# A change to a kernel

A Trainium2 kernel in Tile. Each change is traced through the code before it is run; then its result is given, and at the end why.

## The inputs

From the reference program:

~~~python
D_MODEL = 1024
BATCH = 1
SEQ = 1024
DEPTH = 1
CTX_LEN = 256
GRID_W = 64
HEAD_DIM = 64
GQA_HEADS = 8
GQA_KV_HEADS = 2
GQA_GROUP = GQA_HEADS // GQA_KV_HEADS
DIFF_HEADS = 4
DIFF_V_DIM = 2 * HEAD_DIM
MIX_WIDTH = GQA_HEADS * HEAD_DIM + DIFF_HEADS * DIFF_V_DIM
A_Q_COLS = GQA_HEADS * HEAD_DIM
A_KV_COLS = GQA_KV_HEADS * HEAD_DIM
B_QK_COLS = DIFF_HEADS * 2 * HEAD_DIM
B_V_COLS = DIFF_HEADS * DIFF_V_DIM
QKV_COLS = A_Q_COLS + 2 * A_KV_COLS + 2 * B_QK_COLS + B_V_COLS
Q_BLOCK = 128
ROPE_THETA = 10000.0
N_EXPERTS = 32
TOP_K = 4
D_FF = D_MODEL
SWIGLU_ALPHA = 1.702
SWIGLU_LIMIT = 7.0
EXPERT_BLOCK = 128
N_MOD = 6
EPS = 1e-6
kernel_name = 'hybrid_gqa_diffattn_moe_dit_layer'
_drawn_inputs = setup_inputs
def setup_inputs(seed: int = 0) -> dict:
    key = jax.random.key(seed)
    ks = jax.random.split(key, 21)
    f32 = jnp.float32
    nrm = lambda k, shape, s: jax.random.normal(k, shape, f32) * s
    return {
        'x': nrm(ks[0], (BATCH, SEQ, D_MODEL), 1.0),
        'c': nrm(ks[1], (BATCH, D_MODEL), 1.0),
        'ctx': nrm(ks[2], (BATCH, CTX_LEN, D_MODEL), 1.0),
        'c_ctx': nrm(ks[3], (D_MODEL,), 1.0),
        'w_ada': nrm(ks[4], (DEPTH, D_MODEL, N_MOD * D_MODEL), 0.5 * D_MODEL ** -0.5),
        'b_ada': nrm(ks[5], (DEPTH, N_MOD * D_MODEL), 0.02),
        'g_attn': 1.0 + nrm(ks[6], (DEPTH, D_MODEL), 0.05),
        'w_qkv': nrm(ks[7], (DEPTH, D_MODEL, QKV_COLS), D_MODEL ** -0.5),
        'gqa_q_norm': 1.0 + nrm(ks[8], (DEPTH, HEAD_DIM), 0.05),
        'gqa_k_norm': 1.0 + nrm(ks[9], (DEPTH, HEAD_DIM), 0.05),
        'diff_lambda': nrm(ks[10], (DEPTH, 4, HEAD_DIM), 0.1),
        'diff_subln': 1.0 + nrm(ks[11], (DEPTH, DIFF_V_DIM), 0.05),
        'w_o': nrm(ks[12], (DEPTH, MIX_WIDTH, D_MODEL), MIX_WIDTH ** -0.5),
        'g_ffn': 1.0 + nrm(ks[13], (DEPTH, D_MODEL), 0.05),
        'w_router': nrm(ks[14], (DEPTH, D_MODEL, N_EXPERTS), D_MODEL ** -0.5),
        'b_router': nrm(ks[15], (DEPTH, N_EXPERTS), 0.01),
        'w_in': nrm(ks[16], (DEPTH, N_EXPERTS, D_MODEL, 2 * D_FF), D_MODEL ** -0.5),
        'b_in': nrm(ks[17], (DEPTH, N_EXPERTS, 2 * D_FF), 0.02),
        'w_out': nrm(ks[18], (DEPTH, N_EXPERTS, D_FF, D_MODEL), D_FF ** -0.5),
        'b_out': nrm(ks[19], (DEPTH, N_EXPERTS, D_MODEL), 0.02),
        'g_final': 1.0 + nrm(ks[20], (D_MODEL,), 0.05),
    }
def setup_inputs(seed=0):
    import zlib
    import numpy as np
    out = dict(_drawn_inputs(seed))
    spreads = {}
    factors = {'g_attn': 5.981,
     'gqa_q_norm': 8.0,
     'gqa_k_norm': 8.0,
     'diff_lambda': 3.655,
     'diff_subln': 3.831,
     'b_router': 21.079,
     'b_in': 23.407,
     'b_out': 29.661,
     'g_ffn': 3.292}
    for name, (base, spread) in spreads.items():
        noise = np.random.default_rng([zlib.crc32(name.encode()), seed]).standard_normal(out[name].shape)
        drawn = base * np.exp(spread * noise) if base else spread * noise
        out[name] = __import__('jax').numpy.asarray(drawn.astype(out[name].dtype))
    for name, factor in factors.items():
        out[name] = (out[name] * factor).astype(out[name].dtype)
    return out
~~~

## The kernel

This version passes the check below. Parts that the changes do not touch are left out, as marked.

~~~python
import math
from contextlib import ExitStack
import concourse.bass as bass
import concourse.tile as tile
from concourse import mybir
from concourse.bass import ds
from concourse._compat import with_exitstack
F32 = mybir.dt.float32
F32R = mybir.dt.float32r
BF = mybir.dt.bfloat16
I32 = mybir.dt.int32
U32 = mybir.dt.uint32
AF = mybir.ActivationFunctionType
OP = mybir.AluOpType
AX = mybir.AxisListType
PSUM = bass.MemoryType.PSUM
DRAM = bass.MemoryType.DRAM
D = 1024
# ... lines 19 to 35 left out
class K:
    def __init__(self, ctx, tc, I, out, dbg):
        self.ctx, self.tc, self.nc, self.I, self.out, self.dbg = ctx, tc, tc.nc, I, out, dbg
    def pool(self, name, bufs=1, space=None, ctx=None):
        kw = {"space": space} if space is not None else {}
        return (ctx or self.ctx).enter_context(self.tc.tile_pool(name=name, bufs=bufs, **kw))
    def rsqrt(self, ss, n, scale, tag, eng=None, eps=EPS):
        v, p = eng or self.nc.vector, self.small
        m = p.tile([128, n], F32, name="rs_m", tag=f"{tag}m", bufs=2)
        v.tensor_scalar(m, ss, scale, eps, op0=OP.mult, op1=OP.add)
        y = p.tile([128, n], F32, name="rs_y", tag=f"{tag}y", bufs=2)
        t = p.tile([128, n], F32, name="rs_t", tag=f"{tag}t", bufs=2)
        v.tensor_scalar(y.bitcast(I32), m.bitcast(I32), -0.5, float(0x5F3759DF), op0=OP.mult, op1=OP.add)
        v.tensor_scalar(m, m, -0.5, None, op0=OP.mult)
        for _ in range(3):
# ... lines 51 to 55 left out
            if v is self.nc.gpsimd:
                v.tensor_scalar(t, t, 1.5, None, op0=OP.add)
                v.tensor_tensor(y, y, t, op=OP.mult)
            else:
                v.scalar_tensor_tensor(y, t, 1.5, y, op0=OP.add, op1=OP.mult)
# ... lines 61 to 70 left out
        nc, I = self.nc, self.I
# ... lines 72 to 89 left out
    def stage_a(self):
        nc, I, tc = self.nc, self.I, self.tc
        with ExitStack() as ctx:
            sp = self.pool("a1", ctx=ctx)
            ps = self.pool("aps", space=PSUM, ctx=ctx)
            cols = sp.tile([32, 128], F32, name="cols")
            for i, n in enumerate(("c", "c_ctx", "g_attn")):
# ... lines 97 to 110 left out
            pc = ps.tile([128, 512], F32, name="g", tag="g", bufs=3)
# ... lines 112 to 127 left out
            def to_cols(t):
                with self.ahead('cols'):
                    pt = ps.tile([128, 8, 128], F32, name="t2", tag="t2", bufs=2)
# ... lines 131 to 149 left out
            def ada_steps(b):
                p = ps.tile([128, 512], F32, name="ga", tag="ga", bufs=1)
# ... lines 152 to 155 left out
                def step(k):
# ... lines 157 to 163 left out
                    if k == 6:
                        ba.append(bias_rows(b))
# ... lines 166 to 169 left out
            for k in range(8):
                A0[k]()
                if k in (4, 6, 7):
                    t = (4, 6, 7).index(k)
# ... lines 174 to 178 left out
            def wload(ci, ks):
                with self.ahead(('w', ci)):
                    kind, c0, n, _ = chunks[ci]
                    res = []
                    for k in ks:
# ... lines 184 to 190 left out
                        res.append((wh[:, :n], wl[:, :n]))
# ... lines 192 to 196 left out
            p = ps.tile([128, 4, 128], F32, name="g", tag="g", bufs=3)
            for i in range(4):
                nc.tensor.transpose(p[:, i, :], modr[0][:, 128 * i:128 * i + 128], self.ident)
            A = sp.tile([128, 2, 2, 4], F32, name="A")
            B = sp.tile([128, 2, 2, 4], F32, name="B")
            gcol = cc[:, 16:24].rearrange("p (a b) -> p a b", a=2)
            for s in range(2):
                for j in range(2):
                    nc.vector.tensor_copy(B[:, s, j, :], p[:, :, 32 * j + s])
                    nc.vector.scalar_tensor_tensor(A[:, s, j, :], p[:, :, 32 * (j + 2) + s], 1.0, gcol[:, j, :],
                                                   op0=OP.add, op1=OP.mult)
            A = A.rearrange("p s j i -> p s (j i)")
            B = B.rearrange("p s j i -> p s (j i)")
            hh, hl = {}, {}
            def modulate(t):
                with self.ahead('mod'):
                    s = 0 if t < 8 else 1
                    for k in range(8):
                        if k in (0,2,4,5,7,):
                            nc.vector.tensor_scalar(xT[t][:, k, :], xT[t][:, k, :], A[:, s, k:k + 1],
                                                    B[:, s, k:k + 1], op0=OP.mult, op1=OP.add)
                        else:
                            nc.scalar.activation(xT[t][:, k, :], xT[t][:, k, :], AF.Identity, bias=B[:, s, k:k + 1],
                                                 scale=A[:, s, k:k + 1])
# ... lines 221 to 228 left out
            for i, n in enumerate(("gqa_q_norm", "gqa_k_norm")):
                nc.sync.dma_start(gb[:, i, :], bcast_row(I[n], 0, 64))
            gt = {}
            for i, n in enumerate(("q", "k")):
# ... lines 233 to 258 left out
            def rms_heads(src, nh):
# ... lines 260 to 262 left out
                nc.vector.tensor_reduce(r[:, :nh], s2[:, :nh * 64].rearrange("p (h d) -> p h d", d=64),
                                        axis=AX.X, op=OP.add)
                return self.rsqrt(r[:, :nh], nh, 1.0 / 64, f"rh{nh}")
            def bank():
                return ps.tile([128, 8, 128], F32, name="t2", tag="t2", bufs=2)
# ... lines 268 to 271 left out
            def finish(kind, t, p):
                with self.ahead(('fin', kind)):
# ... lines 274 to 281 left out
                    elif kind == "kava":
# ... lines 283 to 296 left out
                        later.append((step + 3, prep))
# ... lines 298 to 303 left out
                    elif kind == "qa":
# ... lines 305 to 308 left out
                        if t == 0:
# ... lines 310 to 313 left out
                            later.append((step + 3, prep))
                        else:
                            store(self.qd[t * 128:t * 128 + 128, :512], o)
            def gemm(ci, t, W):
                n = chunks[ci][2]
                p = ps.tile([128, 512], F32, name="g", tag="g", bufs=3)
# ... lines 320 to 325 left out
            def ada_sum(b, h, k):
# ... lines 327 to 330 left out
                else:
                    nc.vector.scalar_tensor_tensor(sums[b, h], w, sT[:, k, 0:1], sums[b, h], op0=OP.mult, op1=OP.add)
            def ada_row(b, h):
                if h == 0:
                    mp[b] = ps.tile([128, 512], F32, name="ga", tag="ga", bufs=1)
# ... lines 336 to 340 left out
            for b in (1, 2):
                for h in range(2):
                    for k in range(8):
                        extra.append(lambda b=b, h=h, k=k: ada_sum(b, h, k))
# ... lines 345 to 349 left out
            for ci, (kind, _, _, tiles) in enumerate(chunks):
                nxt = []
                for i, t in enumerate(tiles):
# ... lines 353 to 363 left out
                    while later and later[0][0] <= step:
                        later.pop(0)[1]()
                    if kind in ("qb", "vb"):
                        for _ in range(2):
                            if extra:
                                extra.pop(0)()
                                if len(extra) % 8 == 0:
                                    n = 3 - len(extra) // 8
                                    later.append((step + 1, lambda n=n: ada_row(1 + n // 2, n % 2)))
# ... lines 373 to 380 left out
            for _, f in later:
# ... lines 382 to 414 left out
    def stage_c(self):
        nc, I, tc = self.nc, self.I, self.tc
        with ExitStack() as ctx:
            sp = self.pool("c1", ctx=ctx)
            ps = self.pool("cps", space=PSUM, ctx=ctx)
# ... lines 420 to 422 left out
            def bank():
                return ps.tile([128, 4, 128], F32, name="T", tag="T", bufs=2)
# ... lines 425 to 440 left out
            dl = self.gt2[:, :256].rearrange("p (a d) -> p a d", a=4)
# ... lines 442 to 445 left out
            def scores(Q, kS, pairs):
                M = ps.tile([128, 2, 256], F32, name="SM", tag="SM", bufs=1)
                S = [ps.tile([128, 1024], F32, name=f"S{i}", tag=f"S{i}", bufs=1) for i in range(2)]
# ... lines 449 to 457 left out
            def smax(MS):
                M, S = MS
                mm = self.small.tile([128, 2], F32, name="mm", tag="mm", bufs=3)
                ms = [self.small.tile([128, 1], F32, name="m", tag="m", bufs=6) for _ in range(2)]
# ... lines 462 to 467 left out
            def expo(MS, i, m, l2=None):
                M, S = MS
                P = sp.tile([128, NKEY], F32, name="P", tag="P", bufs=4)
                add = l2 is None
                if add:
# ... lines 473 to 478 left out
                if not add:
                    return P
                nc.vector.tensor_tensor(l, l2[:, 0:1], l2[:, 1:2], op=OP.add)
                return P, l
            def qsteps(t):
                qs = sp.tile([128, 8, 2, 64], F32, name="qs", tag="qs", bufs=1)
                Qs[t] = sp.tile([128, 2, 8, 128], F32R, name="Q", tag="Q", bufs=2)
                f = self.qprep(qs, bank, Qs[t], qr.pop(t))
# ... lines 487 to 489 left out
            def ksteps(t):
                ks = sp.tile([128, 8, 2, 64], F32, name="ks", tag="ks", bufs=1)
                f = self.kprep(ks, bank, kSb, kbr.pop(t), 8, t * 128)
# ... lines 493 to 497 left out
            def probs(u, MS):
# ... lines 499 to 501 left out
                if u < 32:
                    l2 = sp.tile([128, 2, 2], F32, name="l4", tag="l4", bufs=4)
                    with self.ahead(('e0', True)):
                        A = expo(MS, 0, m[0], l2[:, 0, :])
                    with self.ahead(('e1', True)):
                        B = expo(MS, 1, m[1], l2[:, 1, :])
                        ls = sp.tile([128, 2], F32, name="ls", tag="ls", bufs=4)
                        nc.vector.tensor_tensor(ls, l2[:, :, 0], l2[:, :, 1], op=OP.add)
# ... lines 510 to 512 left out
                    SS[u] = (A, B)
                    return
                with self.ahead(('e0', False)):
                    A, lA = expo(MS, 0, m[0])
# ... lines 517 to 522 left out
                nc.vector.scalar_tensor_tensor(A[:, :640], B[:, :640], r, A[:, :640], op0=OP.mult, op1=OP.add)
                nc.vector.scalar_tensor_tensor(A[:, 640:], B[:, 640:], r, A[:, 640:], op0=OP.mult, op1=OP.add)
                SS[u] = (A,)
# ... lines 526 to 528 left out
            for u in range(U + 2):
                t, i = divmod(u, 4)
                tw, pw = [], []
                if 0 <= u - 2 < U:
                    t2, i2 = divmod(u - 2, 4)
                    pv = ps.tile([128, 2, 128], F32, name="pv", tag="pv", bufs=1)
# ... lines 535 to 552 left out
                def tp(g):
                    w = tw[4 * g:4 * g + 4]
                    if w:
                        p = bank()
                        for k, (P, j) in enumerate(w):
                            nc.tensor.transpose(p[:, k, :], P[:, 128 * j:128 * j + 128], self.ident)
                        nc.scalar.activation(PT[u - 1][:, 4 * g:4 * g + len(w), :], p[:, :len(w)], AF.Copy)
                if u < 34:
# ... lines 561 to 565 left out
                    if n:
                        fill.pop(0)()
                    for k in range(5):
                        with self.ahead(('sc', True)):
                            seg[k]()
                        fill.pop(0)()
# ... lines 572 to 607 left out
                if u == 0:
# ... lines 609 to 612 left out
                    nc.vector.tensor_reduce(l2, d4[:, :, 0, :], axis=AX.X, op=OP.add)
# ... lines 614 to 632 left out
        nc, I = self.nc, self.I
# ... lines 634 to 640 left out
    def norm(self, ot, sso, ml):
# ... lines 642 to 646 left out
        nc.gpsimd.tensor_tensor(e2, sso, e2, op=OP.add)
# ... lines 648 to 658 left out
    def stage_d(self):
        nc, I, tc = self.nc, self.I, self.tc
        with ExitStack() as ctx:
            sp = self.pool("d1", ctx=ctx)
            ps = self.pool("dps2", space=PSUM, ctx=ctx)
            gf = sp.tile([128, D], F32, name="gf", tag="xr", bufs=2)
            nc.sync.dma_start(gf, bcast_row(I["g_ffn"], 0, D))
            for j in range(2):
                self.wo.append(self.rt.tile([128, 2, D], F32, name="woc", tag="rout", bufs=2))
# ... lines 668 to 679 left out
            for k in range(8):
# ... lines 681 to 683 left out
                wo.append((wh, wl))
            nc.vector.scalar_tensor_tensor(a2, a2, 1.0, gf, op0=OP.add, op1=OP.mult)
# ... lines 686 to 722 left out
            def shift_logits():
# ... lines 724 to 726 left out
                p = ps.tile([128, 512], F32, name="lg", tag="lg", bufs=2)
# ... lines 728 to 733 left out
            def part_a(t):
# ... lines 735 to 742 left out
                p = ps.tile([128, 2, 512], F32, name="pj", tag="pj", bufs=2)
                parts = [slice(0, D)] if t < NT - 1 else [slice(0, 512), slice(512, D)]
                pf = p.rearrange("p a b -> p (a b)")
                for k, h in [(k, h) for k in range(8) for h in range(2)] if t < NT - 1 else \
                        [(k, h) for h in range(2) for k in range(8)]:
                    wh, wl = wo[k]
                    c = slice(512 * h, 512 * h + 512)
                    self.mm3(p[:, h, :], mh[:, k, :], ml[:, k, :], wh[:, c], wl[:, c], k == 0, k == 7)
                sums = []
                for c in parts:
                    nc.vector.tensor_mul(x1[:, c], pf[:, c], gt1[:, c])
                    nc.vector.tensor_add(x1[:, c], x1[:, c], xr[:, c])
                    sums.append(sp.tile([128, 1], F32, name="s2", tag="s2", bufs=4))
# ... lines 756 to 772 left out
            def main_lists(M4, pos, rec):
# ... lines 774 to 778 left out
                nc.vector.tensor_scalar(val[:, :, 0], d, -1.0, float(-SEQ), op0=OP.mult, op1=OP.add)
# ... lines 780 to 782 left out
                p = ps.tile([128, 512], F32, name="lg", tag="lg", bufs=2)
# ... lines 784 to 786 left out
                def group(c):
# ... lines 788 to 791 left out
                    nc.vector.tensor_copy((self.im, self.gm)[c], p[:, 32 * c:32 * c + 32])
# ... lines 793 to 797 left out
                late.append(group)
# ... lines 799 to 801 left out
            def part_b(t):
                h2, rs = H2.pop(t)
                pt = ps.tile([128, 8, 128], F32, name="pt", tag="pt", bufs=1)
# ... lines 805 to 808 left out
                pl = ps.tile([128, 512], F32, name="lg", tag="lg", bufs=2)
# ... lines 810 to 814 left out
                else:
                    nc.vector.scalar_tensor_tensor(lg, pl[:, :32], rs, cb, op0=OP.mult, op1=OP.add)
# ... lines 817 to 835 left out
                with nc.allow_low_precision("sum of one-hots: exact"):
                    nc.vector.tensor_reduce(Ms, M4.rearrange("p k e -> p e k"), axis=AX.X, op=OP.add)
                pr = ps.tile([128, 512], F32, name="lg", tag="lg", bufs=2)
# ... lines 839 to 843 left out
                nc.vector.tensor_reduce(pos, Mp, axis=AX.X, op=OP.add)
# ... lines 845 to 847 left out
                nc.vector.scalar_tensor_tensor(idx, ixf, float(SLOTS), pos, op0=OP.mult, op1=OP.add)
                nc.vector.tensor_add(cum, cum, Ms)
                for k in range(4):
# ... lines 851 to 857 left out
                    scat.append(i)
            for t in range(NT):
# ... lines 860 to 862 left out
                if t == NT - 1:
                    early.append(early_lists())
                    for k in range(2, 2 + 4):
                        w = self.ri.tile([128, 2048], F32, name="rin", tag="rin", bufs=8)
                        nc.sync.dma_start(w, rows(I["w_in"], k * 128 * 2048, 128, 2048))
                        self.first.append(w)
                if t == 3:
                    shift_logits()
                if t == 2:
                    p = ps.tile([128, 8, 128], F32, name="pt", tag="pt", bufs=1)
# ... lines 873 to 876 left out
                if t == 5:
                    self.first = []
                    for k in range(2):
                        w = self.rt.tile([128, 2 * D], F32, name="rin0", tag="rout", bufs=2)
                        nc.sync.dma_start(w, rows(I["w_in"], k * 128 * 2048, 128, 2048))
                        self.first.append(w)
            ctx.enter_context(tc.manual_schedule())
            part_b(NT - 1)
            pc = ps.tile([128, 512], F32, name="lg", tag="lg", bufs=2)
# ... lines 886 to 892 left out
            nc.vector.tensor_reduce(nb[:, 0:1], gtm, axis=AX.X, op=OP.add)
# ... lines 894 to 905 left out
            nc.vector.tensor_scalar(ob[:, 32:64], ob[:, 32:64], 128.0, 192.0, op0=OP.mult, op1=OP.add)
            nc.vector.tensor_scalar(ob[:, 0:32], ob[:, 0:32], 31.0, None, op0=OP.min)
            nc.vector.scalar_tensor_tensor(ob[:, 0:32], ob[:, 0:32], float(SLOTS), ob[:, 32:64], op0=OP.mult, op1=OP.add)
            nc.vector.tensor_scalar(self.orow, ob[:, 0:32], float(32 * SLOTS - 128), None, op0=OP.min)
            nc.vector.tensor_copy(self.on, ob[:, 64:65])
            late[0](1)
    def biases(self, sp):
        nc, I = self.nc, self.I
        self.mod_row(self.gt2, 5)
        for h in range(4):
            q = slice(32 * h, 32 * h + 32)
            nc.gpsimd.tensor_copy(self.gt2l[q, :], self.gt2[q, 256 * h:256 * h + 256])
        bi, bo = I["b_in"], I["b_out"]
        nc.vector.memset(self.selm.bitcast(F32), 0.0)
        for c in range(2):
            raw = sp.tile([128, 768], F32, name="braw", tag="x1", bufs=2)
            for h in range(2):
                nc.sync.dma_start(raw[32 * h:32 * h + 32, :], rows(bi, 768 * c, 32, 768, 2048))
                q = slice(64 + 32 * h, 96 + 32 * h)
                if c == 0:
                    nc.sync.dma_start(raw[q, :512], rows(bi, 1536, 32, 512, 2048))
                    nc.sync.dma_start(raw[q, 512:], rows(bo, 0, 32, 256, 1024))
                else:
                    nc.sync.dma_start(raw[q, :], rows(bo, 256, 32, 768, 1024))
            b = self.bias[:, 768 * c:768 * c + 768]
            nc.scalar.activation(b, raw, AF.Copy)
            for h in (1, 3):
                q = slice(32 * h, 32 * h + 32)
                nc.vector.tensor_sub(b[q, :], raw[q, :], b[q, :].bitcast(F32))
        for h in range(4):
            q = slice(32 * h, 32 * h + 32)
            nc.vector.tensor_copy(self.selm[q, h // 2, :], self.ident[q, q])
    def stage_e(self):
        nc, I, tc = self.nc, self.I, self.tc
        ep = self.ep
        win, wout = I["w_in"], I["w_out"]
        NE = 32
        with ExitStack() as ctx:
            sp = self.pool("e1", ctx=ctx)
            ps = self.pool("eps", space=PSUM, ctx=ctx)
            ctx.enter_context(tc.manual_schedule())
# ... lines 947 to 953 stand in the diff
                    return sp.tile([128, 2048], F32, name="rin", tag="rinx", bufs=1)
                return self.ri.tile([128, 2048], F32, name="rin", tag="rin", bufs=8)
            def load_in(e, ks=range(8), eng=nc.sync):
                RAW_IN.setdefault(e, list(self.first) if e == 0 else [])
                for k in ks:
                    w = rin()
                    eng.dma_start(w, rows(win, (e * 1024 + k * 128) * 2048, 128, 2048))
                    RAW_IN[e].append(w)
            def load_out(e, cs=range(4), eng=nc.sync):
                R = RAW_OUT.setdefault(e, [None] * 4)
                for c in cs:
                    if e == NE - 1:
                        w = rin()
                    else:
                        w = (self.rt if c < 2 else sp).tile([128, 2048], F32, name="rout", tag="rout", bufs=2)
                    eng.dma_start(w.rearrange("p (k n) -> p k n", k=2),
# ... lines 970 to 978 stand in the diff
                    nc.gpsimd.indirect_dma_start(
                        out=xg, out_offset=None, in_=self.h2d[:, :],
                        in_offset=bass.IndirectOffsetOnAxis(ap=self.im[:, e:e + 1], axis=0))
                XG[e] = [xg]
            def gather_left(e):
                xl = sp.tile([128, 2, 256], F32, name="xgl", tag="xgl", bufs=1)
                for u in range(2):
                    nc.gpsimd.indirect_dma_start(
                        out=xl[:, u, :], out_offset=None, in_=self.h2d.rearrange("t (j d) -> (t j) d", j=4),
                        in_offset=bass.IndirectOffsetOnAxis(ap=self.il[:, u, e:e + 1], axis=0))
                XG[e].append(xl)
            def left_lists():
                LL = sp.tile([32, 64, 2], F32, name="LL", tag="xc", bufs=1)
                nc.sync.dma_start(LL, self.lst.rearrange("(e s) c -> e s c", e=32)[:, 128:192, :])
                jc = sp.tile([128, 1], F32, name="jc")
                for j in range(4):
                    nc.vector.memset(jc[32 * j:32 * j + 32, :], float(j))
                cp = sp.tile([32, 4, 128], F32, name="cp", tag="lnl", bufs=1)
                for u in range(2):
                    for c in range(2):
                        nc.vector.tensor_copy(cp[:, 2 * u + c, :].rearrange("p (j s) -> p j s", j=4),
                                              LL[:, None, 32 * u:32 + 32 * u, c].to_broadcast([32, 4, 32]))
                return cp, jc
            def left_lists2(cp, jc):
                p = ring()[:, :128].rearrange("p (k e) -> p k e", k=4)
                for k in range(4):
                    nc.tensor.transpose(p[:, k, :], cp[:, k, :], self.ident[:32, :32])
                for u in range(2):
                    nc.vector.tensor_scalar(self.il[:, u, :], p[:, 2 * u, :], 4.0, jc, op0=OP.mult, op1=OP.add)
                    nc.vector.tensor_copy(self.gl[:, u, :], p[:, 2 * u + 1, :])
            def sel(e, q, n=128):
                return self.selm[:, q, e:e + 1].to_broadcast([128, n])
            def ring():
                return ps.tile([128, 512], F32, name="r", tag="r", bufs=2)
            def blank():
                p = ring()
                nc.scalar.activation(p, zero.to_broadcast([128, 512]), AF.Copy)
                return p
            def columns(e, g):
                xg = XG[e][0]
                xl = XG[e][1] if g == 2 else None
                if g == 0:
                    x = self.ap.tile([128, 16, 128], F32R, name="xt", tag="Q0" if e else "kSa")
                    XT[e] = x[:, 0:8], x[:, 8:16], sp.tile([128, 4, 128], F32, name="xc", tag="xc", bufs=1)
                xh, xlo, xc = XT[e]
                p = ring()
                for i in range(4):
                    src = xg[:, 512 * g + 128 * i:512 * g + 128 * i + 128] if g < 2 else \
                        xl[:, i // 2, 128 * (i % 2):128 * (i % 2) + 128]
                    nc.tensor.transpose(p[:, 128 * i:128 * i + 128], src, self.ident)
                p3 = p.rearrange("p (k q) -> p k q", k=4)
                if g < 2:
                    nc.scalar.activation(xh[:, 4 * g:4 * g + 4], p3, AF.Copy)
                    nc.vector.tensor_sub(xlo[:, 4 * g:4 * g + 4], p3, xh[:, 4 * g:4 * g + 4].bitcast(F32))
                else:
                    nc.scalar.activation(xc, p3, AF.Copy)
                    XG.pop(e)
            def split_w(src):
                h = sp.tile([128, 1024], F32R, name="wh", tag="wh", bufs=NW)
                l = sp.tile([128, 1024], F32R, name="wl", tag="wl", bufs=NW)
# ... lines 1039 to 1044 left out
            def out_split(e, k):
                HL["out", e, k] = split_w(RAW_OUT[e][k // 2][:, 1024 * (k % 2):1024 * (k % 2) + 1024])
            def in_mm(e, i):
                k, h = divmod(i, 2)
                if i == 0:
                    H[e] = ps.tile([128, 2048], F32, name="H", tag="H", bufs=1)
                for b in (2 * i, 2 * i + 1) if i < 2 else ():
                    c = 512 * b if b < 3 else 0
                    nc.tensor.matmul(H[e][:, 512 * b:512 * b + 512], sel(e, b // 3), self.bias[:, c:c + 512],
                                     start=True, stop=False)
                wh, wl = HL.pop(("in", e, i))
                xh, xlo, _ = XT[e]
                for b in range(2):
                    c = slice(512 * b, 512 * b + 512)
                    self.mm3(H[e][:, 1024 * h + 512 * b:1024 * h + 512 * b + 512], xh[:, k, :], xlo[:, k, :],
                             wh[:, c], wl[:, c], False, k == 7)
            def beyond(e, unit):
                with tc.If(VAL[e] > 128):
                    unit(0)
                    with tc.If(VAL[e] > 160):
                        unit(1)
            def left_in(e):
                xc = XT[e][2]
                ls = L[e]
                VAL[e] = nc.tensor.value_load(self.cnt[0:1, e:e + 1], min_val=0, max_val=1024)
                def unit(u):
                    for f in range(4):
                        o = ls[u][32 * f:32 * f + 32, :]
                        for g in range(2):
                            c = 1024 * g + 256 * f
                            q, c = divmod(c, 1536)
                            nc.tensor.matmul(o[:, 256 * g:256 * g + 256], sel(e, q, 32).bitcast(F32),
                                             self.bias[:, c:c + 256].bitcast(F32), start=g == 0, stop=False,
                                             tile_position=(0, 32 * f))
                    for k in range(8):
                        j, h = divmod(k, 2)
                        for f in range(4):
                            w = RAW_IN[e][k].rearrange("p (g c) -> p g c", g=2)[:, :, 256 * f:256 * f + 256]
                            nc.tensor.matmul(ls[u][32 * f:32 * f + 32, :],
                                             xc[:, 2 * u + h, 32 * j:32 * j + 32], w,
# ... lines 1085 to 1111 stand in the diff
                    x = self.ap.tile([128, 16, 128], F32R, name="at", tag="kSa" if e < NE - 1 else "Q0")
                    ACT[e] = (x[:, 0:8], x[:, 8:16],
                              sp.tile([128, 4, 128], F32, name="ac", tag="ac", bufs=1))
                ah, al, ac = ACT[e]
                p = ring()
                for i in range(4):
                    src = gm[:, 512 * g + 128 * i:512 * g + 128 * i + 128] if g < 2 else \
                        gl[:, i // 2, 128 * (i % 2):128 * (i % 2) + 128]
                    nc.tensor.transpose(p[:, 128 * i:128 * i + 128], src, self.ident)
                p3 = p.rearrange("p (k q) -> p k q", k=4)
                if g < 2:
                    nc.scalar.activation(ah[:, 4 * g:4 * g + 4], p3, AF.Copy)
                    nc.vector.tensor_sub(al[:, 4 * g:4 * g + 4], p3, ah[:, 4 * g:4 * g + 4].bitcast(F32))
                else:
                    nc.scalar.activation(ac, p3, AF.Copy)
# ... lines 1127 to 1133 stand in the diff
                wh, wl = HL.pop(("out", e, k))
                ah, al, _ = ACT[e]
                for b in range(2):
                    c = slice(512 * b, 512 * b + 512)
# ... lines 1138 to 1144 stand in the diff
                                         sel(e, 1, 32).bitcast(F32),
                                         self.bias[:, 512 + 256 * j:768 + 256 * j].bitcast(F32),
                                         start=True, stop=False, tile_position=(0, 32 * j))
                    for k in range(8):
                        jj, h = divmod(k, 2)
                        for j in range(4):
                            nc.tensor.matmul(p[32 * j:32 * j + 32, 256 * u:256 * u + 256],
                                             ac[:, 2 * u + h, 32 * jj:32 * jj + 32],
                                             RAW_OUT[e][k // 2][:, 1024 * (k % 2) + 256 * j:1024 * (k % 2) + 256 * j + 256],
# ... lines 1154 to 1166 stand in the diff
                sc = [nc.gpsimd.indirect_dma_start(
                    out=self.acc[:, :], out_offset=bass.IndirectOffsetOnAxis(ap=self.im[:, e:e + 1], axis=0),
                    in_=o, in_offset=None, compute_op=OP.add)]
                for u in range(2):
                    nc.gpsimd.memset(spacer, 0.0)
                    i = nc.gpsimd.indirect_dma_start(
                        out=self.acc.rearrange("t (j d) -> (t j) d", j=4),
                        out_offset=bass.IndirectOffsetOnAxis(ap=self.il[:, u, e:e + 1], axis=0),
                        in_=ol[:, u, :], in_offset=None, compute_op=OP.add)
                    for x in sc:
                        tc.declare_no_dep(i.ins, x.ins, reason="an expert's tokens are distinct, and so are the dummies")
                    sc.append(i)
            spacer = sp.tile([1, 1], F32, name="spacer")
            zero = sp.tile([128, 1], F32, name="zero")
            nc.vector.memset(zero, 0.0)
            gather_main(0)
            load_in(0, range(6, 8), nc.gpsimd)
            gather_main(1)
            load_in(1, range(2), nc.gpsimd)
            seq = []
            for e in range(NE + 1):
                if e < NE:
                    seq += [("in", e, i) for i in range(16)]
                if e > 0:
                    seq += [("out", e - 1, k) for k in range(8)]
            done = [0, 0]
            def split_ahead(used=0):
                done[1] += used
                while done[0] < min(len(seq), done[1] + NW):
                    kind, e, i = seq[done[0]]
                    if e not in (RAW_IN if kind == "in" else RAW_OUT):
                        break
                    (in_split if kind == "in" else out_split)(e, i)
                    done[0] += 1
# ... lines 1201 to 1236 stand in the diff
                if e == NE - 1:
# ... lines 1238 to 1262 stand in the diff
                        if e < NE - 1:
                            load_out(e)
                        split_ahead()
            result(NE - 1)
    def overflow(self):
        nc, I, tc = self.nc, self.I, self.tc
        with ExitStack() as ctx:
            sp = self.pool("o1", ctx=ctx)
            ps = self.pool("ops", space=PSUM, ctx=ctx)
            one = sp.tile([1, 128], F32, name="one1")
            nc.vector.memset(one, 1.0)
            n = nc.values_load(self.on[0:1, 0:1], min_val=0, max_val=32)
            with tc.For_i(0, n, 1) as i:
                ev = nc.values_load(self.oe[0:1, ds(i, 1)], min_val=0, max_val=31, engines=[mybir.EngineType.SP])
                rv = nc.values_load(self.orow[0:1, ds(i, 1)], min_val=0, max_val=32 * SLOTS - 128,
                                    engines=[mybir.EngineType.SP])
                ll = sp.tile([128, 2], F32, name="oll")
                nc.sync.dma_start(ll, self.lst[ds(rv, 128), :])
                b = sp.tile([1, 3072], F32, name="ob")
                nc.sync.dma_start(b[:, :2048], I["b_in"][0, ds(ev, 1), :])
                nc.sync.dma_start(b[:, 2048:], I["b_out"][0, ds(ev, 1), :])
                ix = sp.tile([128, 1], I32, name="oix")
                nc.vector.tensor_copy(ix, ll[:, 0:1])
                xg = sp.tile([128, D], F32, name="oxg")
                nc.gpsimd.indirect_dma_start(out=xg, out_offset=None, in_=self.h2d[:, :],
                                             in_offset=bass.IndirectOffsetOnAxis(ap=ix[:, 0:1], axis=0))
                def cols(src):
                    c = sp.tile([128, 8, 128], F32, name="oc", tag="oc", bufs=2)
                    for g in range(2):
                        p = ps.tile([128, 4, 128], F32, name="oT", tag="oT", bufs=2)
                        for k in range(4):
                            s = 128 * (4 * g + k)
                            nc.tensor.transpose(p[:, k, :], src[:, s:s + 128], self.ident)
                        nc.scalar.activation(c[:, 4 * g:4 * g + 4, :], p, AF.Copy)
                    return c
                xc = cols(xg)
                H = ps.tile([128, 2048], F32, name="oH")
                for j in range(4):
                    nc.tensor.matmul(H[:, 512 * j:512 * j + 512], one, b[:, 512 * j:512 * j + 512], start=True, stop=False)
                for k in range(8):
                    w = sp.tile([128, 2048], F32, name="ow", tag="ow", bufs=4)
                    nc.sync.dma_start(w, I["w_in"][0, ds(ev, 1), 128 * k:128 * k + 128, :].rearrange("o p n -> (o p) n"))
                    for j in range(4):
                        nc.tensor.matmul(H[:, 512 * j:512 * j + 512], xc[:, k, :], w[:, 512 * j:512 * j + 512],
                                         start=False, stop=k == 7)
                gm = sp.tile([128, D], F32, name="ogm")
                sg = sp.tile([128, D], F32, name="osg")
                ln = sp.tile([128, D], F32, name="oln")
                nc.vector.tensor_scalar(gm, H[:, :1024], 7.0, None, op0=OP.min)
                nc.scalar.activation(sg, gm, AF.Sigmoid, scale=1.702)
                nc.vector.tensor_scalar(ln, H[:, 1024:], 7.0, -7.0, op0=OP.min, op1=OP.max)
                nc.vector.tensor_mul(sg, gm, sg)
                nc.vector.scalar_tensor_tensor(gm, ln, 1.0, sg, op0=OP.add, op1=OP.mult)
                ac = cols(gm)
                y = ps.tile([128, 1024], F32, name="oy")
# ... lines 1318 to 1327 left out
                nc.vector.scalar_tensor_tensor(o, y, ll[:, 1:2], self.gt2, op0=OP.mult, op1=OP.mult)
                nc.gpsimd.indirect_dma_start(out=self.acc[:, :],
                                             out_offset=bass.IndirectOffsetOnAxis(ap=ix[:, 0:1], axis=0),
                                             in_=o, in_offset=None, compute_op=OP.add)
    def final(self):
        nc, I = self.nc, self.I
        with ExitStack() as ctx:
# ... lines 1335 to 1339 left out
            for t in range(NT):
                y.append(sp.tile([128, D], F32, name="y", tag="y", bufs=8))
                nc.sync.dma_start(y[t], self.acc[t * 128:t * 128 + 128, :])
            for g in ((0, 1), (2, 3, 4), (5, 6, 7)):
                s2 = sp.tile([128, 3], F32, name="fs2", tag="fs2", bufs=3)
                for i, t in enumerate(g):
# ... lines 1346 to 1348 left out
                for i, t in enumerate(g):
# ... lines 1350 to 1352 left out
def layer(ctx, tc, I, out, dbg=None, stages="acdef"):
# ... lines 1354 to 1363 left out
    k.gm = ep.tile([128, 32], F32, name="gmain")
    k.il = ep.tile([128, 2, 32], I32, name="il")
    k.gl = ep.tile([128, 2, 32], F32, name="gleft")
# ... lines 1367 to 1369 left out
    k.on = ep.tile([1, 1], I32, name="on")
    k.gt2 = ep.tile([128, D], F32, name="gt2")
# ... lines 1372 to 1412 left out
    I = {n[3:]: nc.dram_tensor(n, a.shape, mybir.dt.from_np(a.dtype), kind="ExternalInput").ap()
         for n, a in arrays.items()}
# ... lines 1415 to 1419 left out
~~~

## The check

Each version is built for the chip and then run in the instruction-level simulator with its race detector on. The run must end, and the outputs must be finite and agree with the reference within bounds. A version can fail by a data race, a semaphore race, a deadlock, NaN or inf, wrong values, a read of memory that it has not written, or a refusal by the build. The simulator fills memory that was never written with NaN and refuses most reads of bytes that still belong to an earlier tile. Tile gives a tile its slot at its first write; tiles of one tag take their slots in the order in which the code first writes them, while other ready work may be reordered; a deadlock over slots is found when the kernel is built.

## Change 1, to the kernel above

~~~diff
--- before.py
+++ after.py
@@ -947,7 +947,7 @@
             RAW_IN, RAW_OUT, XG, XT, ACT, H, L, Y, HL = {}, {}, {}, {}, {}, {}, {}, {}, {}
             VAL = {}
             nrin = [len(self.first) - 2]
-            NW = 5
+            NW = 6
             def rin():
                 nrin[0] += 1
                 if nrin[0] % 9 >= 8:
@@ -970,9 +970,6 @@
                                   bass.AP(tensor=wout.tensor, offset=wout.offset + (e * 1024 + c * 256) * 1024,
                                           ap=[[1024, 128], [128 * 1024, 2], [1, 1024]]))
                     R[c] = w
-            def gather(e):
-                gather_main(e)
-                gather_left(e)
             def gather_main(e):
                 xg = self.xg0 if e == 0 else sp.tile([128, D], F32, name="xg", tag="xg", bufs=1)
                 if e > 0:
@@ -1085,27 +1082,31 @@
                                              start=False, stop=k == 7, tile_position=(0, 32 * f))
                 beyond(e, unit)
             A, AL = {}, {}
-            COLS, KB, ACI, RI, LB, KAB = (1, 3, 4), 5, (3, 5, 7), 1, 11, 6
-            def act_a(e):
+            def clamp_g(e):
                 gm = sp.tile([128, D], F32, name="ga", tag="ga", bufs=1)
+                nc.vector.tensor_scalar(gm, H[e][:, :1024], 7.0, None, op0=OP.min)
+                A[e] = [gm]
+            def gelu(e):
+                nc.scalar.activation(A[e][0], A[e][0], AF.Gelu_apprx_sigmoid)
+            def clamp_l(e):
                 ln = sp.tile([128, D], F32, name="ln", tag="ln", bufs=1)
-                nc.vector.tensor_scalar(gm, H[e][:, :1024], 7.0, None, op0=OP.min)
-                nc.scalar.activation(gm, gm, AF.Gelu_apprx_sigmoid)
                 nc.vector.tensor_scalar(ln, H[e][:, 1024:], 7.0, -7.0, op0=OP.min, op1=OP.max)
-                A[e] = [gm, ln]
-            def act_l(e):
+                A[e].append(ln)
+            def clamp_left(e):
                 gm = sp.tile([128, 2, 256], F32, name="gal", tag="gal", bufs=1)
                 ln = sp.tile([128, 2, 256], F32, name="lnl", tag="lnl", bufs=1)
                 for u in range(2):
                     nc.vector.tensor_scalar(gm[:, u], L[e][u][:, :256], 7.0, None, op0=OP.min)
                     nc.vector.tensor_scalar(ln[:, u], L[e][u][:, 256:], 7.0, -7.0, op0=OP.min, op1=OP.max)
-                nc.scalar.activation(gm, gm, AF.Gelu_apprx_sigmoid)
                 AL[e] = [gm, ln]
-            def act_b(e):
-                gm, ln, gl, ll = A[e] + AL[e]
+            def gelu_left(e):
+                nc.scalar.activation(AL[e][0], AL[e][0], AF.Gelu_apprx_sigmoid)
+            def act(e):
+                gm, ln = A[e]
                 nc.vector.scalar_tensor_tensor(gm, ln, 1.0, gm, op0=OP.add, op1=OP.mult)
-                nc.vector.scalar_tensor_tensor(gl.rearrange("p u c -> p (u c)"), ll.rearrange("p u c -> p (u c)"), 1.0,
-                                               gl.rearrange("p u c -> p (u c)"), op0=OP.add, op1=OP.mult)
+            def act_left(e):
+                gl, ll = [x.rearrange("p u c -> p (u c)") for x in AL[e]]
+                nc.vector.scalar_tensor_tensor(gl, ll, 1.0, gl, op0=OP.add, op1=OP.mult)
             def act_cols(e, g):
                 gm, gl = A[e][0], AL[e][0]
                 if g == 0:
@@ -1127,7 +1128,8 @@
                     A.pop(e)
             def out_mm(e, k):
                 if k == 0:
-                    Y[e] = [ps.tile([128, 512], F32, name="y", tag="y", bufs=2) for _ in range(2)]
+                    y = ps.tile([128, 1024], F32, name="y", tag="y", bufs=1)
+                    Y[e] = [y[:, :512], y[:, 512:], y]
                     for b in range(2):
                         nc.tensor.matmul(Y[e][b], sel(e, 1), self.bias[:, 512 + 512 * b:1024 + 512 * b],
                                          start=True, stop=False)
@@ -1138,7 +1140,7 @@
                     self.mm3(Y[e][b], ah[:, k, :], al[:, k, :], wh[:, c], wl[:, c], False, k == 7)
             def left_out(e):
                 ac = ACT[e][2]
-                p = Y[e][2]
+                p = Y[e][3]
                 def unit(u):
                     for j in range(4):
                         nc.tensor.matmul(p[32 * j:32 * j + 32, 256 * u:256 * u + 256],
@@ -1154,13 +1156,10 @@
                                              start=False, stop=k == 7, tile_position=(0, 32 * j))
                 beyond(e, unit)
             def result(e):
-                y0, y1, yl = Y.pop(e)
-                o = sp.tile([128, D], F32, name="o", tag="o", bufs=1)
-                for b, y in enumerate((y0, y1)):
-                    c = slice(512 * b, 512 * b + 512)
-                    nc.vector.scalar_tensor_tensor(o[:, c], y, self.gm[:, e:e + 1], self.gt2[:, c],
-                                                   op0=OP.mult, op1=OP.mult)
-                ol = sp.tile([128, 2, 256], F32, name="ol", tag="ol", bufs=1)
+                y, yl = Y.pop(e)[2:]
+                o = sp.tile([128, D], F32, name="o", tag="ln", bufs=1)
+                nc.vector.scalar_tensor_tensor(o, y, self.gm[:, e:e + 1], self.gt2, op0=OP.mult, op1=OP.mult)
+                ol = sp.tile([128, 2, 256], F32, name="ol", tag="lnl", bufs=1)
                 for u in range(2):
                     nc.vector.scalar_tensor_tensor(ol[:, u], yl[:, 256 * u:256 * u + 256], self.gl[:, u, e:e + 1],
                                                    self.gt2l, op0=OP.mult, op1=OP.mult)
@@ -1201,36 +1200,73 @@
             columns(0, 0)
             split_ahead()
             columns(0, 1)
+            def around_in(e, i, side):
+                if e == 0:
+                    if (i, side) == (0, '>'):
+                        LLS.extend(left_lists())
+                    if (i, side) == (2, '>'):
+                        left_lists2(*LLS)
+                        gather_left(0)
+                        load_out(0, range(2, 4), nc.gpsimd)
+                    if i in (9, 10) and side == '>':
+                        columns(1, i - 9)
+                    if (i, side) == (11, '>'):
+                        columns(0, 2)
+                        gather_left(1)
+                        L[e] = [blank(), blank()]
+                else:
+                    if (i, side) == (0, '<') and e > 1:
+                        result(e - 2)
+                    if i in (2, 4, 6) and side == '<':
+                        act_cols(e - 1, i // 2 - 1)
+                    if (i, side) == (8, '>'):
+                        columns(e, 2)
+                        if e + 1 < NE:
+                            gather_left(e + 1)
+                    if (i, side) == (9, '<'):
+                        L[e] = [blank(), blank()]
+                if (i, side) == (15, '<'):
+                    clamp_g(e)
+            def around_out(e, k, side):
+                if e < NE:
+                    if (k, side) == (0, '<'):
+                        gelu(e)
+                    if (k, side) == (2, '>'):
+                        gelu_left(e)
+                if e < NE - 1:
+                    if (k, side) == (3, '<'):
+                        columns(e + 1, 0)
+                        columns(e + 1, 1)
+                    if (k, side) == (6, '<'):
+                        act(e)
+                    if (k, side) == (7, '>'):
+                        act_left(e)
+                if e == NE - 1:
+                    if (k, side) == (3, '<'):
+                        act(e)
+                        act_left(e)
+                    if k in (5, 6, 7) and side == '<':
+                        act_cols(e, k - 5)
+                if (k, side) == (4, '>'):
+                    Y[e - 1].append(blank())
+            LLS = []
             for e in range(NE + 1):
                 if 0 < e < NE - 1:
-                    gather(e + 1)
+                    gather_main(e + 1)
                 for i in range(16 if e < NE else 0):
                     in_mm(e, i)
+                    around_in(e, i, '<')
                     if e > 0 or i < 13:
                         split_ahead(1)
                     else:
                         done[1] += 1
-                    if i == RI and e > 1:
-                        result(e - 2)
-                    if i in ACI and e > 0:
-                        act_cols(e - 1, ACI.index(i))
-                    if i == 0 and e == 0:
-                        LLS = left_lists()
-                    if i == 2 and e == 0:
-                        left_lists2(*LLS)
-                        gather_left(0)
-                        load_out(0, range(2, 4), nc.gpsimd)
-                    if i in (9, 10) and e == 0:
-                        columns(1, i - 9)
-                    if i == 11 and e == 0:
-                        columns(0, 2)
-                        gather_left(1)
-                    if i == LB:
-                        L[e] = [blank(), blank()]
+                    around_in(e, i, '>')
                 if e == NE:
                     result(e - 2)
+                if e == 0:
+                    gelu(0)
                 if e < NE:
-                    act_a(e)
+                    clamp_l(e)
                     left_in(e)
                 if e + 1 < NE:
                     load_in(e + 1, range(8) if e else range(2, 8))
@@ -1238,25 +1274,19 @@
                     load_out(e)
                 if e == 0:
                     load_out(0, range(2))
-                    act_l(0)
+                    clamp_left(0)
+                    gelu_left(0)
                     split_ahead()
-                    columns(1, 2)
                 elif e < NE:
-                    act_l(e)
+                    clamp_left(e)
                 for k in range(8 if e > 0 else 0):
                     out_mm(e - 1, k)
+                    around_out(e, k, '<')
                     split_ahead(1)
-                    if e < NE:
-                        if k in COLS and e + 1 < NE:
-                            columns(e + 1, COLS.index(k))
-                        if k == (KAB if e < NE - 1 else 3):
-                            act_b(e)
-                        if e == NE - 1 and k in (5, 6, 7):
-                            act_cols(e, (5, 6, 7).index(k))
-                    if k == KB:
-                        Y[e - 1].append(blank())
+                    around_out(e, k, '>')
                 if e == 0:
-                    act_b(e)
+                    act(e)
+                    act_left(e)
                 if e > 0:
                     left_out(e - 1)
                     if e < NE:
~~~

### Trace

1. Hunks in order.
   - `NW = 5` to `6`: tags `wh` and `wl` get a sixth 4096-byte slot, and the split runs one deeper.
   - `gather` goes; `gather_main` and `gather_left` are called apart (tags `xg`, `xgl`).
   - `act_a/l/b` split into `clamp_g`, `gelu`, `clamp_l`, `clamp_left`, `gelu_left`, `act`, `act_left` (tags `ga`, `ln`, `gal`, `lnl`).
   - `Y` becomes one [128,1024] PSUM tile with `bufs=1`; the blank moves to index 3.
   - `result` reads `y` whole; `o` moves to tag `ln`, `ol` to `lnl`.
   - `around_in`/`around_out` carry the placement; the loops call them.

2. PSUM banks in e1. `H` takes 2048 fp32 = 4 banks, `r` 2, and `y` 1×2 where it was 2×1. The sum is 8 of 8. Each matmul writes `Y[e][0]` or `Y[e][1]`, 512 columns on a bank boundary, and its bias matmul has `start=True` per bank, so no group clears the other's bits. `result` reads 1024 columns in one VectorE instruction with one PSUM tensor, just as `clamp_g` reads `H[e][:, :1024]`. The Trainium skill's PSUM page limits VectorE to one PSUM tensor input; `self.gt2` is in SBUF. Legal.

3. Indices of `Y`. `[y0, y1, y]`, then `Y[e - 1].append(blank())` at k=4 gives index 3. `left_out` reads `Y[e][3]` after the loop, and `Y.pop(e)[2:]` is `[y, yl]`. The append stands outside the `e < NE` tests, so e=32 also does it for Y[31].

4. Is `y` with one slot released in time? In iteration e, `out_mm(e-1, 0)` first writes it; the previous reader is `result(e-2)` at (0,'<') of the same iteration, or under `if e == NE`. That precedes it. `result(e-2)` runs once per expert: e=2..31 gives 0..29, e=32 gives 30, the end gives 31.

5. Does `o` in `ln` close a cycle? Iteration e=5: `ln` of expert 4 was last read by `act(4)` at k=6 of iteration 4; `o` of expert 3 is written at i=0 of iteration 5; `clamp_l(5)` after i=15 waits for that scatter. The scatter's queue, GpSimd, holds `gather_main(6)`, waiting on `columns(5,1)` from iteration 4, and later `gather_left(6)`, waiting on `columns(5,2)` at i=8. Neither needs `clamp_l(5)`. For `lnl`: `act_left(4)` at k=7 '>', then `ol` of 3, then `clamp_left(5)`. First iteration: `cp` in `lnl` is read by `left_lists2` at i=2, before `clamp_left(0)`. Last: in iteration 31, `act(31)` and `act_left(31)` come at k=3, before `result(30)` and `result(31)`. Ordered.

6. Ring slots (`r`, 2), with a free-pool allocation. Iteration e=5: `act_cols` at i=2,4,6 and `columns(5,2)` at i=8 '>' run while both slots are free, since Y[3]'s blank was read out at i=0. `L[5]` takes both at i=9. No ring use follows until `clamp_left(5)`. At k=3, `columns(6,0)` and `columns(6,1)` rotate; at k=4 the blank of Y[4] holds one until i=0 of iteration 6. Iteration 0: `columns(1,0)`, `columns(1,1)` at i=9,10, `columns(0,2)` at 11, then `L[0]`; the old `columns(1,2)` is gone and is done at e=1, i=8. Iteration 31: blank at k=4, then `act_cols(31, 0..2)` at k=5,6,7 on the one free slot, each released by its copy (for the first two, by the subtraction after it).

7. Iteration 31, k=7: `act_cols(31,2)` writes tag `ac` (1 slot) while `left_out(30)`, after the loop, still reads expert 30's `ac`. Can ScalarE block for ever? The copy waits for TensorE's `left_out(30)`. TensorE's stream is `out_mm(30,7)`, four transposes, `left_out(30)`; its inputs are the blank (k=4), `RAW_OUT[30]` and the old `ac`, all issued earlier. The split now sits behind the copy, but it feeds only `out_mm(31,·)`. `left_out` needs none of it, so the copy is freed.

8. Gathers. `gather_main(e+1)` sets `XG[e+1]` for e=1..30, and `gather_left(e+1)` appends at i=8 after `columns(e,2)` has read `xgl` and popped `XG[e]`. e=1: `XG[1]` came from `gather_main(1)` and its left part at e=0, i=11, after `columns(0,2)`. e=31: `columns(31,2)` reads the gather of e=30; no further gather. `columns(e+1,0/1)` needs only index 0. The `xc` slot goes by first write: LL, expert 0 at i=11, expert 1 at e=1 i=8; `left_in(0)` reads before the latter.

9. `NW = 6` against the raw loads. Before the loop six splits need RAW_IN[0][0..2], and `self.first` has six entries. At e=0, i=12, `done[1]`=13, so up to 19 splits: ("in",1,0..2) needs RAW_IN[1][0..1], which are the two loaded by `load_in(1, range(2), nc.gpsimd)`. From i=13 on no split happens until `load_in(1, 2..7)` is written; then 22 splits reach i=5, k=2, present. At e=1, i=15: 38, ("out",0,0..5), and all four RAW_OUT[0] exist. At k=2: 41, ("in",2,0), after `load_in(2)`. At e=31, k=2: ("out",31,0), after `load_out(31)`. Split n needs the slot of n−6, used by the matmul just written. No cycle.

10. Activation order. `clamp_g` at (15,'<') follows `in_mm(e,15)`, and the gate half closed at i=14. `gelu` at k=0, or after the loop for e=0; `clamp_l` appends the second entry before `act`. `gelu_left` (k=2) precedes `act_left` (k=7, or 3 for e=31). `act_cols(e)` follows in every case. `ga` of e−1 is last read at i=4 and `gal` at i=6, before `clamp_g(e)` and `clamp_left(e)`. `LLS` is a list made before the loop and extended at i=0.

11. SBUF per partition. New slots 2×4096 = 8192; removed `o` 4096 and `ol` 2048; growth 2048 bytes. The larger visible e1 tags: `xg` 4096, `rinx` 8192, `rout` 16384, `xgl` 2048, `xc` 2048, `lnl` 2048, `wh`+`wl` 49152, `ga` 4096, `ln` 4096, `gal` 2048, `ac` 2048, in all 96256. `ri` 65536 and `rt` 16384 make 178176; `kSa` and `Q0` at 8192 each make 194560 if no larger tile shares them. `gt2` 4096, `bias` 6144 and `gt2l` 1024 make 205824; the small index tiles add about 2 KiB. The limit in the Trainium skill's SBUF page is about 208 KiB = 212992. The places of `xg0` and the `small` pool are left out, so the total cannot be closed; what is printed stays below the limit.

12. Weighing: every moved access closes on a printed line. The riskiest new access is `o` in the slot of `ln`, closed by `act(e)` at (6,'<') before `result` in the next iteration. What stays open is space, 2 KiB of growth with some allocations unseen. The forecast is that the version passes, with a refusal for space as the main alternative.

Verdict before the run: it passes the check (chance of passing: 82 in 100).

### Result

The version passed the check. It also gave the right result on a Trainium2 chip.

## Why change 1 passed

A near version deadlocked:

~~~text
DeadlockException: Deadlock detected!
Tile ac_26828 (needed by I-26868, InstActivation from kernel.py::1127) is waiting for a slot of tag 'ac' (without tag= or offset=, a tile's tag is its name) of pool 'e1' (bufs=1); all of that tag's slots are held by ac_26490.
If the tiles on a line above must be live at the same time, raise bufs= for their tag or give some of them another tag.
  line 1446, in kernel: with tile.TileContext(nc) as tc:
~~~

From that version to this one:

~~~diff
--- before.py
+++ after.py
@@ -1248,5 +1248,5 @@
                     if k in (5, 6, 7) and side == '<':
                         act_cols(e, k - 5)
-                if (k, side) == ((7 if e == NE - 1 else 4), '>'):
+                if (k, side) == (4, '>'):
                     Y[e - 1].append(blank())
             LLS = []
~~~

The place where the near version breaks is the trip `e == NE - 1`, the last that runs `in_mm`. At k=7 `act_cols(31, 2)` writes `ac` for expert 31 with `nc.scalar.activation(ac, p3, AF.Copy)`. Tag `ac` has one slot, held by expert 30 until `left_out(30)`, written after the k loop, has read it. `left_out(30)` also accumulates into `Y[30][3]`, and that blank is filled by a ScalarE copy in `blank()`.

The line that keeps it right is `if (k, side) == (4, '>'):`. The blank's copy is written at k=4, ahead of the `ac` copy at k=7, so TensorE can finish `left_out(30)` and free the slot.

The near version differs only there: for the trip `e == NE - 1` the blank moved to `(7, '>')`, behind the `ac` copy. Then the `ac` copy waits for `left_out(30)`, which waits for a blank queued behind that copy. The message names `ac_26828` waiting while `ac_26490` holds the slot; that these are experts 31 and 30 is likely, since it gives no expert. The one-slot rule comes from the message, the written order from the code under `tc.manual_schedule()`, and ScalarE's strict FIFO from the Trainium skill's TensorE page. The kernel before the change was protected by `KB = 5`.

The trace in hindsight. The forecast was right. Step 7 decided it: it asked whether ScalarE could block on tag `ac`, and closed on "the blank (k=4)", which is exactly the line that the near version moved. The recounts hold: growth of 8192 − 6144 = 2048 bytes, PSUM 4 + 2 + 2 = 8 banks, and splits 19, 22, 38 and 41. Step 11 rested on left-out allocations and an estimate of about 2 KiB for small tiles; the successful build settles that space suffices. Step 6 assumed free-pool allocation for the ring; the result shows no deadlock there but does not test the assumption separately. The chip run shows a right result for this version.

To carry over. When work is moved within a manually scheduled loop, check for each one-slot tag that the last reader of the old tile depends on nothing queued behind the new tile's write on the same engine, any trip with a special placement included.
